# A change to a kernel

A Trainium2 kernel in Tile. Each change is traced through the code before it is run; then its result is given, and at the end why.

## The inputs

From the reference program:

~~~python
D_MODEL = 1024
BATCH = 1
SEQ = 512
DEPTH = 2
WINDOWS = (128, 512, 2048)
DILATIONS = (1, 4, 16)
N_GROUPS = 3
HEADS_PER_GROUP = 8
HEAD_DIM = 128
N_ATTN_HEADS = N_GROUPS * HEADS_PER_GROUP
ATTN_OUT_WIDTH = HEADS_PER_GROUP * HEAD_DIM
QKV_WIDTH = N_GROUPS * 3 * HEADS_PER_GROUP * HEAD_DIM
NUM_BUCKETS = 32
MAX_DISTANCE = 2048
LRU_WIDTH = D_MODEL
LRU_BLOCKS = 4
LRU_BLOCK_WIDTH = LRU_WIDTH // LRU_BLOCKS
LRU_CONV_WIDTH = 4
LRU_C = 8.0
D_FF = 3 * D_MODEL
FFN_CONV_WIDTH = 3
RMS_EPS = 1e-6
NEG_INF = -1e30
N_ATTN_LAYERS = (DEPTH + 1) // 2
N_LRU_LAYERS = DEPTH // 2
kernel_name = "hybrid_dilated_attn_rglru_convffn"
_drawn_inputs = setup_inputs
def setup_inputs(seed: int = 0) -> dict:
    key = jax.random.key(seed)
    ks = jax.random.split(key, 32)
    f32 = jnp.float32
    nrm = lambda k, shape, s: jax.random.normal(k, shape, f32) * s
    gain = lambda k: 1.0 + 0.05 * jax.random.normal(k, (DEPTH, D_MODEL), f32)
    a_target = jax.random.uniform(ks[20], (N_LRU_LAYERS, LRU_WIDTH), f32, 0.9, 0.999)
    p = a_target ** (1.0 / LRU_C)
    lam = jnp.log(p) - jnp.log1p(-p)
    return {
        "x": nrm(ks[0], (BATCH, SEQ, D_MODEL), 1.0),
        "norm_mix_pre": gain(ks[1]),
        "norm_mix_post": gain(ks[2]),
        "norm_ffn_pre": gain(ks[3]),
        "norm_ffn_post": gain(ks[4]),
        "rel_bias": nrm(ks[5], (NUM_BUCKETS, N_ATTN_HEADS), 0.5),
        "attn_w_qkv": nrm(ks[6], (N_ATTN_LAYERS, D_MODEL, QKV_WIDTH), D_MODEL ** -0.5),
        "attn_w_o": nrm(ks[7], (N_ATTN_LAYERS, ATTN_OUT_WIDTH, D_MODEL), ATTN_OUT_WIDTH ** -0.5),
        "lru_w_in": nrm(ks[8], (N_LRU_LAYERS, D_MODEL, 2 * LRU_WIDTH), D_MODEL ** -0.5),
        "lru_conv_w": nrm(ks[9], (N_LRU_LAYERS, LRU_CONV_WIDTH, LRU_WIDTH), LRU_CONV_WIDTH ** -0.5),
        "lru_conv_b": nrm(ks[10], (N_LRU_LAYERS, LRU_WIDTH), 0.02),
        "lru_ga_w": nrm(ks[11], (N_LRU_LAYERS, LRU_BLOCKS, LRU_BLOCK_WIDTH, LRU_BLOCK_WIDTH), LRU_BLOCK_WIDTH ** -0.5),
        "lru_ga_b": nrm(ks[12], (N_LRU_LAYERS, LRU_BLOCKS, LRU_BLOCK_WIDTH), 0.02),
        "lru_gx_w": nrm(ks[13], (N_LRU_LAYERS, LRU_BLOCKS, LRU_BLOCK_WIDTH, LRU_BLOCK_WIDTH), LRU_BLOCK_WIDTH ** -0.5),
        "lru_gx_b": nrm(ks[14], (N_LRU_LAYERS, LRU_BLOCKS, LRU_BLOCK_WIDTH), 0.02),
        "lru_lambda": lam,
        "lru_w_out": nrm(ks[15], (N_LRU_LAYERS, LRU_WIDTH, D_MODEL), LRU_WIDTH ** -0.5),
        "ffn_w_up": nrm(ks[16], (DEPTH, D_MODEL, 2 * D_FF), D_MODEL ** -0.5),
        "ffn_conv_w": nrm(ks[17], (DEPTH, FFN_CONV_WIDTH, 2 * D_FF), FFN_CONV_WIDTH ** -0.5),
        "ffn_conv_b": nrm(ks[18], (DEPTH, 2 * D_FF), 0.02),
        "ffn_w_down": nrm(ks[19], (DEPTH, D_FF, D_MODEL), D_FF ** -0.5),
    }
def setup_inputs(seed=0):
    import zlib
    import numpy as np
    out = dict(_drawn_inputs(seed))
    spreads = {}
    factors = {'lru_ga_b': 28.589, 'lru_gx_b': 8.0}
    for name, (base, spread) in spreads.items():
        noise = np.random.default_rng([zlib.crc32(name.encode()), seed]).standard_normal(out[name].shape)
        drawn = base * np.exp(spread * noise) if base else spread * noise
        out[name] = __import__('jax').numpy.asarray(drawn.astype(out[name].dtype))
    for name, factor in factors.items():
        out[name] = (out[name] * factor).astype(out[name].dtype)
    return out
~~~

## The kernel

This version passes the check below. Parts that the changes do not touch are left out, as marked.

~~~python
import math
from contextlib import ExitStack
import numpy as np
import concourse.bass as bass
import concourse.tile as tile
from concourse import mybir
from concourse.masks import make_identity
from concourse._compat import with_exitstack
F32 = mybir.dt.float32
F32R = mybir.dt.float32r
I32 = mybir.dt.int32
AF = mybir.ActivationFunctionType
ALU = mybir.AluOpType
AX = mybir.AxisListType
P = 128
S = 512
D = 1024
KD = D // P
HEADS = 8
HD = 128
D_FF = 3 * D
EPS = 1e-6
NEG = -1e30
BUCKETS = 32
MAX_DISTANCE = 2048
SCALE = HD**-0.5
TOE = 384
W_UNITS = 8
RAW_BUFS = 3
GEN_BUFS = 29
TOE_BUFS = 2
CP_PAD = 8
WARM = 14
SHORT_ORDER = [
    ([0, 1], [0, 1, 2]), ([0], [3]), ([2, 3], [0]), ([1], [3]), ([2, 3], [1]), ([2], [2, 3]), ([3], [2, 3]),
]
LAST_ORDER = [
    ([0, 1], [0, 1, 2]), ([2], [0]), ([0], [3]), ([1], [3]), ([3], [0]), ([2, 3], [1]), ([2], [2, 3]), ([3], [2, 3]),
]
VALUE_STEPS = [("l", 1, 1), ("l", 2, 0), ("l", 2, 1), ("l", 3, 0), ("l", 3, 1), ("s", 0, 0)]
VALUE_STEPS += [("s", 0, 2), ("s", 0, 3), ("s", 1, 0), ("s", 1, 1), ("s", 1, 2), ("s", 1, 3)]
def _bucket(dist):
    max_exact = BUCKETS // 2
    d = np.maximum(dist, 1).astype(np.float64)
    large = max_exact + (
        np.log(d / max_exact) / np.log(MAX_DISTANCE / max_exact) * (BUCKETS - max_exact)
    ).astype(np.int32)
    large = np.minimum(large, BUCKETS - 1)
    return np.where(dist < max_exact, dist, large).astype(np.int32)
def _layout_constants():
    onehot = np.zeros((BUCKETS + 1, 3, TOE), np.float32)
    j = np.arange(TOE)
    n0, n1 = 255 - j, 127 - j
    rows = [
        np.where((n0 >= 0) & (n0 <= 128), _bucket(np.clip(n0, 0, 128)), BUCKETS),
        np.where((n1 >= 0) & (n1 <= 127), _bucket(np.clip(n1, 0, 127) * 4), BUCKETS),
        np.where((n1 >= 0) & (n1 <= 127) & (n1 % 4 == 0), _bucket(np.clip(n1, 0, 127) // 4 * 16), BUCKETS),
    ]
    for g in range(3):
        onehot[rows[g], g, j] = 1.0
    p = np.arange(P)
    e = np.zeros((P, 4, P), np.float32)
    for a in range(4):
        e[p, a, 32 * a + p // 4] = 1.0
    back = (p[:, None] % 32 == p[None, :] // 4).astype(np.float32)
    block = (p[:, None] // 32 == np.arange(4)[None, :]).astype(np.float32)
    res = (p[:, None] % 4 == np.arange(4)[None, :]).astype(np.float32)
    return {"c_onehot": onehot, "c_e": e, "c_back": back, "c_res": np.concatenate([res, block], 1)}
@with_exitstack
# ... lines 70 to 98 left out
):
    nc = tc.nc
    ctx.enter_context(tc.manual_schedule())
    cp = ctx.enter_context(tc.tile_pool(name="cp", bufs=1))
    twice = cp.tile([P, CP_PAD], F32, tag="pad", name="pad")
    htp = ctx.enter_context(tc.tile_pool(name="htp", bufs=1))
    wp = ctx.enter_context(tc.tile_pool(name="wp", bufs=W_UNITS))
    gp = ctx.enter_context(tc.tile_pool(name="gp", bufs=GEN_BUFS))
    sp = ctx.enter_context(tc.tile_pool(name="sp", bufs=8))
    pp = ctx.enter_context(tc.tile_pool(name="pp", bufs=8, space=bass.MemoryType.PSUM))
    dp = ctx.enter_context(tc.tile_pool(name="dp", bufs=1, space=bass.MemoryType.DRAM))
    uid = [0]
    def nm(s):
        uid[0] += 1
        return f"{s}{uid[0]}"
    def gen(dt=F32, s="g"):
        return gp.tile([P, 512], dt, tag="g", name=nm(s))
    def psum(s="ps"):
        return pp.tile([P, 512], F32, tag="ps", name=nm(s))
    def small(cols, s="s"):
        return sp.tile([P, cols], F32, tag=f"s{cols}", name=nm(s))
    mm = nc.tensor.matmul
    ident = cp.tile([P, P], F32, tag="ident", name="ident")
    make_identity(nc, ident)
    xs_sb = []
    def load_x(t, cuts=1):
        xt = htp.tile([P, D], F32, tag="x", name=nm("x"), bufs=4)
        n = D // cuts
        for i in range(cuts):
            c = slice(i * n, (i + 1) * n)
            nc.sync.dma_start(xt[:, c], x[0, t * P : (t + 1) * P, c])
        return xt
    def gains(*srcs, eng=nc.gpsimd):
        g = cp.tile([P, 2, D], F32, tag="gain", name=nm("gain"))
        for i, (src, layer) in enumerate(srcs):
            row = src[layer]
            eng.dma_start(g[:, i, :], bass.AP(tensor=row.tensor, offset=row.offset, ap=[[0, P], [1, D]]))
        return [g[:, i, :] for i in range(2)]
    def split(hi, lo, raw):
        nc.scalar.activation(hi, raw, AF.Copy)
        nc.vector.tensor_tensor(lo, raw, hi.bitcast(F32), op=ALU.subtract)
    plan = []
    state = {"dma": 0, "cv": 0, "live": 0, "next": 0, "read": 0, "hold": False}
    raws, units, pieces = {}, {}, []
    sides, first_tiles = [], []
    total = {}
    def parts_of(kind, raw):
        if kind == "feat":
            return [raw[:, :, m * P : (m + 1) * P] for m in range(2)]
        if kind == "held":
            total["held"] = raw
            return []
        if kind in ("value", "sum0", "sum"):
            return [raw[:, 2 * i : 2 * i + 2, :] for i in range(2)]
        if kind == "rows":
            return [raw[:, i : i + 1, :] for i in range(2)]
        return [raw]
    def pump(limit=2, now=False):
        for _ in range(limit):
            while not pieces and state["cv"] < state["dma"]:
                i = state["cv"]
                pieces.extend((i, j, u) for j, u in enumerate(parts_of(plan[i][0], raws.pop(i))))
                state["cv"] += 1
            if pieces and state["live"] < W_UNITS:
                i, j, raw = pieces.pop(0)
                last = not pieces
                if plan[i][0] in ("sum0", "sum"):
                    raw = added(plan[i][0], j, raw)
                    if last:
                        state["read"] += 1 + (plan[i][0] == "sum0")
                        last = False
                hi, lo = (
                    wp.tile([P] + list(raw.shape[1:]), F32R, tag=t, name=nm("w" + t)) for t in ("hi", "lo")
                )
                if i < 2 or now:
                    low_parts()
                    h = raw.shape[1] // 2
                    cuts = [(slice(None), slice(0, h)), (slice(None), slice(h, 2 * h))]
                    if raw.shape[1] == 1:
                        cuts = [(slice(None), slice(0, 1), slice(n, n + 512)) for n in (0, 512)]
                    for c in cuts:
                        split(hi[c], lo[c], raw[c])
                    state["read"] += last
                else:
                    nc.scalar.activation(hi, raw, AF.Copy)
                    low_parts()
                    late.append((i, j, lo, raw, hi, last))
                units[i, j] = (hi, lo)
                state["live"] += 1
            loads()
    late = []
    def low_parts():
        for _, _, lo, raw, hi, last in late:
            nc.vector.tensor_tensor(lo, raw, hi.bitcast(F32), op=ALU.subtract)
            state["read"] += last
        late.clear()
    def added(kind, j, raw):
        if kind == "sum0" and j == 0:
            total["sum"] = cp.tile([P, 4, 512], F32, tag="gain", name=nm("sum"))
        h = slice(2 * j, 2 * j + 2)
        part = total["sum"][:, h, :]
        nc.vector.tensor_tensor(part, total["held"][:, h, :] if kind == "sum0" else part, raw, op=ALU.add)
        return part
    def loads():
        while state["dma"] < len(plan) and state["dma"] - state["read"] < RAW_BUFS:
            load()
    def load():
        i = state["dma"]
        kind, kd, cols, srcs = plan[i]
        raw = wp.tile([P, kd, cols], F32, tag="raw", name=nm("raw"), bufs=RAW_BUFS)
        at = 0
        for src, n in srcs:
            if i < 2:
                for k in (0, 2):
                    nc.sync.dma_start(raw[:, k : k + 2, :], src[:, k : k + 2, :])
            else:
                nc.sync.dma_start(raw[:, :, at : at + n] if kd == 4 and cols == 512 else raw[:, at : at + n, :], src)
            at += n
        raws[i] = raw
        state["dma"] += 1
    def chunk():
        i = state["next"]
        state["next"] += 1
        return i
    def take(i, j):
        while (i, j) not in units:
            before = state["live"]
            pump(1, True)
            assert before != state["live"]
        if any((i, j) == key[:2] for key in late):
            low_parts()
        return units[i, j]
    def done(n=1):
        state["live"] -= n
    def side(steps, delay=1, late=False):
        sides.append([delay, steps, late])
    def tick():
        run_sides(False)
        if not state["hold"]:
            pump(1 if state["live"] >= W_UNITS - 2 else 2)
        else:
            low_parts()
            loads()
        run_sides(True)
    def run_sides(late):
        for s in list(sides):
            if s[2] != late:
                continue
            s[0] -= 1
            if s[0] <= 0:
                try:
                    s[0] = next(s[1])
                except StopIteration:
                    sides.remove(s)
    def drain():
        while sides:
            tick()
    def w_cols(w, c0):
        plan.append(("feat", KD, 256, [(w[:, c0 : c0 + 256].rearrange("(k p) c -> p k c", p=P), KD)]))
    def w_value(w, *cuts):
        for i in range(2):
            rows = w[i * 512 : (i + 1) * 512, :]
            plan.append(
                ("value", 4, 512, [(rows[:, c0 : c0 + n].rearrange("(k p) c -> p k c", p=P), n) for c0, n in cuts])
            )
    def w_quarter(kind, w, i, cuts):
        rows = w[i * 512 : (i + 1) * 512, :]
        plan.append(
            (kind, 4, 512, [(rows[:, c0 : c0 + n].rearrange("(k p) c -> p k c", p=P), n) for c0, n in cuts])
        )
    def w_rows(w, r0):
        plan.append(("rows", 2, D, [(w[r0 : r0 + 256, :].rearrange("(k p) c -> p k c", p=P), 2)]))
    PASSES = [(0, 0), (0, 1), (1, 0)]
    def mm3(dst, l, r, start, stop):
        for n, (a, b) in enumerate(PASSES):
            mm(dst, l[a], r[b], start=start and n == 0, stop=stop and n == 2)
    def rms(parts, before=None, after=None):
        ss, b, v, y, q = small(2), small(1), small(1), small(1), small(1)
        for i, h in enumerate(parts):
            junk = gen(s="junk")
            nc.scalar.activation(junk, h, AF.Square, accum_out=ss[:, i : i + 1])
            if i == 0:
                if before:
                    before()
                nc.vector.tensor_scalar(b, ss[:, 0:1], 1.0 / D, EPS, op0=ALU.mult, op1=ALU.add)
        if after:
            after()
        nc.scalar.activation(y, ss[:, 1:2], AF.Sqrt, scale=1.0 / D, bias=b)
        nc.vector.scalar_tensor_tensor(v, ss[:, 1:2], 1.0 / D, b, op0=ALU.mult, op1=ALU.add)
# ... lines 288 to 291 left out
    def root_table():
        one = small(1)
        nc.scalar.activation(one, ident[:, 0:1], AF.Sqrt)
    def halves(ap):
        return [ap[:, 0:512], ap[:, 512:1024]]
    def new_hT():
        return tuple(htp.tile([P, KD, S], F32R, tag=f"hT{i}", name=nm(f"hT{i}")) for i in range(2))
    def prenorm(t, hT, g, wait):
        xh, gh = halves(xs_sb[t]), halves(g)
        xs = [gen(s="xs") for _ in range(2)]
        def gained(i):
            nc.vector.tensor_tensor(xs[i], xh[i], gh[i], op=ALU.mult)
        y, q = rms(xh, lambda: gained(0), lambda: gained(1))
        for i in range(2):
            nc.vector.tensor_scalar(xs[i], xs[i], y, q, op0=ALU.mult, op1=ALU.mult)
        yield wait
        transposed(t, xs, hT)
    def transposed(t, xs, hT, parts=(0, 1)):
        for i in parts:
            ps = psum("tr")
            for k in range(4):
                nc.tensor.transpose(ps[:, k * P : (k + 1) * P], xs[i][:, k * P : (k + 1) * P], ident)
            ps3 = ps.rearrange("p (k c) -> p k c", k=4)
            hi = hT[0][:, 4 * i : 4 * i + 4, t * P : (t + 1) * P]
            lo = hT[1][:, 4 * i : 4 * i + 4, t * P : (t + 1) * P]
            nc.scalar.activation(hi, ps3, AF.Copy)
            nc.vector.tensor_tensor(lo, ps3, hi.bitcast(F32), op=ALU.subtract)
    def first_norm(tiles, g):
# ... lines 320 to 333 left out
        nc.vector.tensor_scalar(b, ss, -0.5 / D, -0.5 * EPS, op0=ALU.mult, op1=ALU.add)
        yield xs
        nc.vector.scalar_tensor_tensor(v, s1, -0.5 / D, b, op0=ALU.mult, op1=ALU.add)
        nc.scalar.activation(y, v, AF.Sqrt, scale=-2.0)
# ... lines 338 to 344 left out
        for j, t in enumerate(tiles):
            for i, h in enumerate(halves(xs_sb[t])):
                nc.vector.scalar_tensor_tensor(
                    xs[t][i], h, y[:, j : j + 1], halves(g)[i], op0=ALU.mult, op1=ALU.mult
                )
        yield xs
    def postnorm(t, banks, g, final):
        xh, gh = halves(xs_sb[t]), halves(g)
        u = [gen(s="post") for _ in range(2)]
        def gained(i):
            nc.vector.tensor_tensor(u[i], banks[i], gh[i], op=ALU.mult)
        y, q = rms(banks, lambda: gained(0), lambda: gained(1))
        nc.vector.tensor_tensor(y, y, q, op=ALU.mult)
        for i in range(2):
            nc.vector.scalar_tensor_tensor(xh[i], u[i], y, xh[i], op0=ALU.mult, op1=ALU.add)
            if final:
                nc.sync.dma_start(out[0, t * P : (t + 1) * P, i * 512 : (i + 1) * 512], xh[i])
    def norms(t, banks, post_g, pre_g, hT):
        state["hold"] = t >= 2
        postnorm(t, banks, post_g, hT is None)
        if hT is not None:
            yield from prenorm(t, hT, pre_g, 3 if t == 3 else 4)
        if t == 3:
            state["hold"] = False
    def feat(W, hT, dst, n0, n1):
        for k in range(KD):
            mm3(
                dst[:, n0:n1],
                [w[:, k, :] for w in W],
                [h[:, k, n0:n1] for h in hT],
                k == 0,
                k == KD - 1,
            )
    def feat_tiles(n, hT, sink, halves=False):
        if halves:
            ids = [chunk() for _ in range(n)]
            W = {}
            banks = [psum() for _ in range(2 * n)]
            for hf in range(2):
                for j in range(2 * n):
                    if not hf:
                        W[j] = take(ids[j // 2], j % 2)
                    feat(W[j], hT, banks[j], hf * 256, hf * 256 + 256)
                    if hf:
                        done()
                        sink(j, banks[j])
                    tick()
            return
        for c in range(n):
            i = chunk()
            for m in range(2):
                ps = psum()
                feat(take(i, m), hT, ps, 0, S)
                done()
                sink(2 * c + m, ps)
                tick()
    def rows_proj(nchunks, act, order, post, pre):
        A = {}
        seq = []
        for _, cs in order:
            seq += [k for c in cs for k in (2 * c, 2 * c + 1) if k not in seq]
        def prep(n):
            for k in seq[:n]:
                a = None if k in A else act(k)
                if a:
                    A[k] = a
        def run():
            return rows_run(nchunks, A, prep, seq, order, post, pre)
        return prep, run
    def rows_run(nchunks, A, prep, seq, order, post, pre):
        post_g, pre_g = gains(*[g for g in (post, pre) if g is not None])
        hT = new_hT() if pre is not None else None
        W, banks = {}, {}
        left = {}
        uses = {k: 8 for k in range(2 * nchunks)}
        root_table()
        for tiles, chunks in order:
            for c in chunks:
                if c not in W:
                    i = chunk()
                    W[c] = (i, 0), (i, 1)
                last = len(tiles) == 1
                if last:
                    prep(seq.index(2 * c) + 4)
                    loop = [[(tiles[0], i, kk) for i in range(2) for kk in range(2)]]
                else:
                    loop = [[(t, i, kk) for t in tiles for i in range(2)] for kk in range(2)]
                for n, part in enumerate(loop):
                    prep(seq.index(2 * c + n) + 3)
                    for t, i, kk in part:
                        k = 2 * c + kk
                        if t not in banks:
                            banks[t] = [psum("acc"), psum("acc")]
                            left[t] = [2 * nchunks, 2 * nchunks]
                        mm3(
                            banks[t][i],
                            [a[:, t * P : (t + 1) * P] for a in A[k]],
                            [v[:, 0, i * 512 : (i + 1) * 512] for v in take(*W[c][kk])],
                            left[t][i] == 2 * nchunks,
                            left[t][i] == 1,
                        )
                        left[t][i] -= 1
                        uses[k] -= 1
                        if not uses[k]:
                            done()
                    for t in tiles:
                        if left[t] == [0, 0]:
                            side(norms(t, banks[t], post_g, pre_g, hT))
                    tick()
        return hT
    def act_split(srcs):
        def f(k):
            if isinstance(srcs, dict) and k not in srcs:
                return None
            hi, lo = gen(F32R, "ahi"), gen(F32R, "alo")
            split(hi, lo, srcs[k])
            return hi, lo
        return f
    def columns(parts):
        n = sum(c for _, c in parts)
        st = gen(s="st")
        at = 0
        for src, c in parts:
            nc.gpsimd.dma_start(st[at : at + c, :P], src)
            at += c
        ps = psum("cols")
        nc.tensor.transpose(ps[:, :n], st[:n, :P], ident[:n, :n])
        res = cp.tile([P, n], F32, tag=f"cols{n}", name=nm("cols"), bufs=4 if n == 96 else 1)
        nc.vector.tensor_copy(res, ps[:, :n])
        return res
    ffn_cols, lru_cols = {}, []
    def feature_columns():
        v = lambda r: r.rearrange("(j p) -> j p", p=P)
        v2 = lambda r: r.rearrange("n (j p) -> (n j) p", p=P)
        cl = columns(
            [(v(lru_conv_w[0, k]), 8) for k in range(4)]
            + [(v(lru_conv_b[0]), 8), (v2(lru_ga_b[0]), 8), (v2(lru_gx_b[0]), 8), (v(lru_lambda[0]), 8)]
        )
        lam = cl[:, 56:64]
        la, z, sv, s2, qv = (small(8) for _ in range(5))
        c8 = cp.tile([P, 8], F32, tag="c8", name="c8")
        nc.vector.scalar_tensor_tensor(z, lam, -1.0, lam, op0=ALU.mult, op1=ALU.min)
        nc.scalar.activation(z, z, AF.Exp)
        nc.vector.tensor_scalar(sv, z, 2.0, None, op0=ALU.add)
        nc.vector.reciprocal(sv, sv)
        nc.vector.tensor_tensor(sv, sv, z, op=ALU.mult)
        nc.vector.tensor_tensor(s2, sv, sv, op=ALU.mult)
        nc.vector.tensor_scalar(qv, s2, 1.0 / 17.0, None, op0=ALU.mult)
        for n in (15, 13, 11, 9, 7, 5, 3):
            nc.vector.scalar_tensor_tensor(qv, qv, 1.0 / n, s2, op0=ALU.add, op1=ALU.mult)
        nc.vector.scalar_tensor_tensor(qv, qv, 1.0, sv, op0=ALU.add, op1=ALU.mult)
        nc.vector.tensor_scalar(la, lam, 0.0, 8.0, op0=ALU.min, op1=ALU.mult)
        nc.vector.scalar_tensor_tensor(c8, qv, -16.0, la, op0=ALU.mult, op1=ALU.add)
        nc.vector.tensor_scalar(cl[:, 56:64], c8, -1.0, None, op0=ALU.mult)
        nc.vector.tensor_scalar(twice, c8, 2.0, None, op0=ALU.mult)
        lru_cols.extend([cl, c8])
        yield 1
        for layer in range(2):
            cw, cb = ffn_conv_w[layer], ffn_conv_b[layer]
            ca = columns([(v(cw[0]), 48), (v(cw[1]), 48)])
            cc = columns([(v(cw[2]), 48), (v(cb), 48)])
            ffn_cols[layer] = (ca, cc)
            yield 1
    def ffn(layer, hT, post, pre):
        ca, cc = ffn_cols[layer]
        def conv(ps, j):
            u = gen(s="u")
            nc.scalar.activation(
                u, ps, AF.Identity, scale=cc[:, j : j + 1], bias=cc[:, 48 + j : 49 + j]
            )
            for d, wc in ((1, ca[:, 48 + j : 49 + j]), (2, ca[:, j : j + 1])):
                nc.vector.scalar_tensor_tensor(
                    u[:, d:], ps[:, : S - d], wc, u[:, d:], op0=ALU.mult, op1=ALU.add
                )
            return u
        gv = []
        def sink(b, ps, j):
            m = b % 2
            if b < 2:
                u = conv(ps, 2 * j + m)
                nc.scalar.activation(u, u, AF.Gelu_apprx_tanh)
                gv.append(u)
            else:
                u = conv(ps, 24 + 2 * j + m)
                nc.vector.tensor_tensor(gv[2 * j + m], gv[2 * j + m], u, op=ALU.mult)
# ... lines 530 to 532 left out
        for j in range(12):
            if j == 11:
                prep(3)
            feat_tiles(2, hT, lambda b, ps: sink(b, ps, j), j == 0)
        return run()
    def attention(hT, post, pre):
        e_sb = gen(s="e")
        back = cp.tile([P, P], F32, tag="back", name="back")
        res2 = cp.tile([P, 8], F32, tag="res", name="res")
        res, block = res2[:, 0:4], res2[:, 4:8]
        rowv = [dp.tile([8, TOE], F32, name=f"rowv{g}") for g in range(3)]
        skew = [dp.tile([8, P, TOE], F32, name=f"skew{g}") for g in range(3)]
        def biases():
            rb = cp.tile([BUCKETS + 1, 24], F32, tag="rb", name="rb")
            nc.gpsimd.memset(rb, NEG)
            nc.gpsimd.dma_start(rb[:BUCKETS, :], rel_bias)
            ohs = [gen(s="oh") for _ in range(3)]
            for g in range(3):
                nc.gpsimd.dma_start(ohs[g][: BUCKETS + 1, :TOE], c_onehot[:, g, :])
            yield 1
            for g in range(3):
                bv = gen(s="bv")
                ps = psum("bv")
                mm(ps[:8, :TOE], rb[:, g * 8 : (g + 1) * 8], ohs[g][: BUCKETS + 1, :TOE], start=True, stop=True)
                nc.vector.tensor_copy(bv[:8, :TOE], ps[:8, :TOE])
                nc.gpsimd.dma_start(rowv[g], bv[:8, :TOE])
                nc.gpsimd.dma_start(
                    skew[g],
                    bass.AP(tensor=rowv[g].tensor, offset=rowv[g].offset, ap=[[TOE, 8], [0, P], [1, TOE]]),
                )
                yield 3
            nc.gpsimd.dma_start(e_sb, c_e.rearrange("p a u -> p (a u)"))
            nc.gpsimd.dma_start(back, c_back)
            nc.gpsimd.dma_start(res2, c_res)
            yield 1
            yield from feature_columns()
        def toeplitz(dst, g, h, n):
            o = skew[g].offset + h * P * TOE + 127
            nc.gpsimd.dma_start(dst, bass.AP(tensor=skew[g].tensor, offset=o, ap=[[TOE - 1, P], [1, n]]))
        vrows = []
        st0 = cp.tile([P, 4, 2, 8], F32, tag="st0", name="st0")
        o0 = []
        def qk(ps, scale, permute):
            o = gen(s="qk")
            dst = o.rearrange("p (r u) -> p r u", r=4) if permute else o
            src = ps.rearrange("p (u r) -> p r u", r=4) if permute else ps
            if scale is not None:
                nc.scalar.activation(dst, src, AF.Copy, scale=scale)
            else:
                nc.vector.tensor_copy(dst, src)
            return o
        def values(vs):
            ids = [chunk(), chunk()]
            banks = {}
            begin = first_tiles[0] if first_tiles else None
            for t in range(4):
                if begin and t < 2:
                    begin(t)
                banks[t] = psum("v")
                for u in range(4):
                    W = take(ids[u // 2], u % 2)
                    steps = [(k, a, b) for k in (2 * u, 2 * u + 1) for a, b in PASSES]
                    if begin and t == 0:
                        steps.sort(key=lambda s: PASSES.index(s[1:]))
                    for k, a, b in steps:
                        mm(
                            banks[t],
                            hT[a][:, k, t * P : (t + 1) * P],
                            W[b][:, k % 2, :],
                            start=(k, a, b) == (0, 0, 0),
                            stop=(k, a, b) == (KD - 1, 1, 0),
                        )
                    if t == 3 and u % 2:
                        done(2)
                if begin and t == 0:
                    continue
                if begin and t == 1:
                    begin(2)
                for u in (0, 1) if begin and t == 1 else (t,):
                    o = gen(s="v")
                    nc.scalar.activation(o, banks[u], AF.Copy)
                    vs.append(o)
                tick()
        def sums(n):
            def cut(i, j, h):
                return hT[h][:, 4 * i : 4 * i + 4, j * 256 : (j + 1) * 256]
            made, run = {}, []
            terms_of = {
                3: [((1, 1), 1), ((0, 1), -1)],
                2: [((0, 0), 1)],
                4: [((1, 0), -1)],
                1: [((0, 1), 1), ((0, 0), -1)],
            }
            def make(*names):
                for name in names:
                    if name in (3, 1):
                        run[:] = [gp.tile([P, 4, 256], F32, tag="run", name=nm("run"), bufs=1)]
                    hi, lo = (htp.tile([P, 4, 256], F32R, tag="x", name=nm("T"), bufs=4) for _ in range(2))
                    made[name] = hi, lo
                    r = run[0]
                    parts = [(cut(*ij, x).bitcast(F32), sg) for ij, sg in terms_of[name] for x in range(2)]
                    if name in (3, 1):
                        (a, _), (b, _) = parts[:2]
                        nc.vector.tensor_tensor(r, a, b, op=ALU.add)
                        parts = parts[2:]
                    for a, sg in parts:
                        nc.vector.tensor_tensor(r, r, a, op=ALU.add if sg > 0 else ALU.subtract)
                    nc.scalar.activation(hi, r, AF.Copy)
                    yield 1
                    nc.vector.tensor_tensor(lo, r, hi.bitcast(F32), op=ALU.subtract)
                    yield 1
            return made, make
        def product(banks, act):
            i = chunk()
            for j in range(2):
                W = take(i, j)
                for u in range(2):
                    for k in range(2):
                        for n, (a, b) in enumerate(PASSES):
                            mm(
                                banks[u],
                                act(a)[:, 2 * j + k, u * P : (u + 1) * P],
                                W[b][:, k, :],
                                start=(j, k, n) == (0, 0, 0),
                                stop=(j, k, n) == (1, 1, 2),
                            )
                done()
        def value_steps(p0):
            vds = [dp.tile([S, 512], F32, name=f"vrows{p0 + i}") for i in range(2)]
            vrows.extend(vds)
            T, make = sums(p0)
            def block(i, j):
                return lambda a: hT[a][:, 4 * i : 4 * i + 4, j * 256 : (j + 1) * 256]
            def total_of(name):
                return lambda a: T[name][a]
            def two():
                return [psum("vq") for _ in range(2)]
            def out(p, s, tiles):
                for u in range(2):
                    t = 2 * s + u
                    nc.sync.dma_start(vds[p][t * P : (t + 1) * P, :], tiles[u])
            def each(dst, a, b, op):
                for u in range(2):
                    nc.vector.tensor_tensor(dst[u], a[u], b[u], op=op)
            def steps():
                q = two()
                c = [gen(s="c") for _ in range(2)]
                product(q, block(0, 0))
                for u in range(2):
                    nc.scalar.activation(c[u], q[u], AF.Copy)
                q = two()
                product(q, block(1, 0))
                o = [gen(s="v") for _ in range(2)]
                each(o, c, q, ALU.add)
                out(0, 0, o)
                side(make(3, 2), late=True)
                yield
                chunk()
                q = two()
                y = [gen(s="y") for _ in range(2)]
                product(q, total_of(3))
                each(y, c, q, ALU.add)
                side(make(4), late=True)
                yield
                q = two()
                product(q, total_of(2))
                each(y, q, y, ALU.subtract)
                each(c, q, c, ALU.subtract)
                side(make(1), late=True)
                yield
                q = two()
                product(q, block(1, 1))
                each(c, q, c, ALU.subtract)
                yield
                q = two()
                product(q, total_of(4))
                o = [gen(s="v") for _ in range(2)]
                each(o, y, q, ALU.subtract)
                out(1, 0, o)
                yield
                chunk()
                q = two()
                product(q, total_of(1))
                each(y, y, q, ALU.add)
                each(c, c, q, ALU.subtract)
                out(1, 1, y)
                out(0, 1, c)
                yield
            return steps()
        def by_residue(vd, vs):
            for r in range(4):
                o = gen(s="vp")
                nc.sync.dma_start(o, vd.rearrange("(u r) c -> r u c", r=4)[r])
                vs.append(o)
        def qk_sink(q, k, permute):
            def f(b, ps):
                (q if b % 4 < 2 else k).append(qk(ps, SCALE if b % 4 < 2 else None, permute))
            return f
        def vtile(vs, t, part):
            return vs[t][:, part * P : (part + 1) * P]
        def scores(dst, ps, bias, mx):
            nc.vector.tensor_tensor_reduce(
                dst, ps, bias, scale=1.0, scalar=3 * NEG, op0=ALU.add, op1=ALU.max, accum_out=mx
            )
        def local(h, hh, q, k, v):
            T = gp.tile([P, 256], F32, tag="toe", name=nm("toe"), bufs=TOE_BUFS)
            toeplitz(T, 0, h, 256)
            L = [gen(s="L") for _ in range(2)]
            Sp = [psum("S") for _ in range(2)]
            mx = small(4)
            for a in range(4):
                o = (a % 2) * 256
                lo, k0 = (P, 0) if a == 0 else (0, (a - 1) * P)
                mm(Sp[a // 2][:, o + lo : o + 256], q[hh][:, a * P : (a + 1) * P], k[hh][:, k0 : (a + 1) * P],
                   start=True, stop=True)
            for a in range(4):
                o = (a % 2) * 256
                lo = P if a == 0 else 0
                scores(L[a // 2][:, o + lo : o + 256], Sp[a // 2][:, o + lo : o + 256], T[:, lo:], mx[:, a : a + 1])
            neg = small(4)
            nc.vector.tensor_scalar(neg, mx, -1.0, None, op0=ALU.mult)
            nc.vector.tensor_copy(st0[:, :, 0, h], mx)
            for a in range(4):
# ... lines 756 to 758 left out
                nc.scalar.activation(ls, ls, AF.Exp, bias=neg[:, a : a + 1], accum_out=st0[:, a, 1, h : h + 1])
            yield 3
            blocks = [(a, j) for a in range(4) for j in range(2) if a or j]
            pts = {}
            for c in range(2):
# ... lines 764 to 773 left out
                for n, b in enumerate(grp):
                    pts[b] = pt[:, n * P : (n + 1) * P]
            yield 1
            po = psum("O")
            for a in range(4):
# ... lines 779 to 783 left out
            od = dp.tile([P, 512], F32, name=f"o0d{h}")
            nc.sync.dma_start(od, o)
            o0.append(od)
        def strided(h, hh, qks, v, ahead=None):
# ... lines 788 to 792 left out
            def exps(L, neg, gi):
                for r in range(4):
                    c = slice(r * P, (r + 1) * P)
                    nc.scalar.activation(
                        L[:, c], L[:, c], AF.Exp, bias=neg[:, r : r + 1],
                        accum_out=s12[:, 4 * gi + r : 4 * gi + r + 1],
                    )
            for gi in range(2):
                q, k = qks[gi]
                T = gp.tile([P, 256], F32, tag="toe", name=nm("toe"), bufs=TOE_BUFS)
                toeplitz(T[:, :P], gi + 1, h, P)
                ps = psum("S")
                for r in range(4):
                    c = slice(r * P, (r + 1) * P)
                    mm(ps[:, c], q[hh][:, c], k[hh][:, c], start=True, stop=True)
                L = gen(s="L")
                for r in range(4):
# ... lines 810 to 812 left out
                if ahead and not gi:
                    n1 = small(4)
                    nc.vector.tensor_scalar(n1, mx[:, 0:4], -1.0, None, op0=ALU.mult)
                    exps(L, n1, 0)
                    yield 1
            M, nM, den, rden, w = small(4), small(4), small(4), small(4), small(8)
            c0, c1 = w[:, 0:4], w[:, 4:8]
            nc.vector.tensor_tensor(M, mx[:, 0:4], mx[:, 4:8], op=ALU.max)
            nc.vector.tensor_tensor(M, M, st1[:, 0, h, :], op=ALU.max)
            nc.vector.tensor_scalar(nM, M, -1.0, None, op0=ALU.mult)
            nc.vector.tensor_tensor(c0, st1[:, 0, h, :], M, op=ALU.subtract)
            if ahead:
# ... lines 825 to 829 left out
            exps(Ls[1], nM, 1)
            yield 1
            nc.vector.tensor_tensor(den, c0, st1[:, 1, h, :], op=ALU.mult)
            if ahead:
# ... lines 834 to 848 left out
            )
            yield 2 if ahead else 3
            pts = []
            for L in Ls:
# ... lines 853 to 859 left out
            pc = psum("c0")
            mm(pc[:, :16], back, cb, start=True, stop=True)
            cm, cn = small(16), small(4)
            nc.vector.tensor_tensor(
# ... lines 864 to 868 left out
            nc.vector.tensor_tensor(o3, o3, cn.unsqueeze(2).to_broadcast([P, 4, P]), op=ALU.mult)
            yield 2 if ahead else 4
            po = psum("O")
            for r in range(4):
                c = slice(r * P, (r + 1) * P)
                for gi in range(2):
                    mm(po[:, c], vtile(v, r, 2 * gi + hh), pts[gi][:, c], start=gi == 0, stop=gi == 1)
            pt0 = psum("OT")
            for a in range(4):
                c = slice(a * P, (a + 1) * P)
                nc.tensor.transpose(pt0[:, c], ow[:, c], ident)
            o = gen(s="oT")
            nc.scalar.activation(o.rearrange("p (u r) -> p r u", r=4), po.rearrange("p (r u) -> p r u", r=4), AF.Copy)
            nc.vector.tensor_tensor(o, o, pt0, op=ALU.add)
            oT[h] = o
        st1_box, oT = [], {}
        def regroup():
            sel = gen(s="sel")
            nc.vector.tensor_tensor(
                sel[:, :256].rearrange("p (m r) -> p m r", r=4),
                st0.rearrange("p a s h -> p (a s h)").unsqueeze(2).to_broadcast([P, 64, 4]),
                res.unsqueeze(1).to_broadcast([P, 64, 4]),
                op=ALU.mult,
            )
            yield 1
            pst = psum("st")
            for a in range(4):
                mm(pst[:, :64], e_sb[:, a * P : (a + 1) * P], sel[:, a * 64 : (a + 1) * 64], start=a == 0, stop=a == 3)
            st1 = cp.tile([P, 2, 8, 4], F32, tag="st1", name="st1")
            nc.vector.tensor_copy(st1.rearrange("p s h r -> p (s h r)"), pst[:, :64])
            st1_box.append(st1)
        build = biases()
        next(build)
        def one(g):
            yield next(g)
        def value_all():
            for p0 in (0, 2):
                yield from value_steps(p0)
        steps = value_all()
        def step(*at):
            if at in VALUE_STEPS:
                next(steps)
                tick()
        for hp in range(4):
            q, k = [], []
            if hp % 2 == 0:
                v = []
                values(v)
            if hp == 0:
                first_tiles.clear()
                side(build)
            sink = qk_sink(q, k, False)
            for j in range(2):
                feat_tiles(1, hT, lambda m, ps: sink(2 * j + m, ps))
                step("l", hp, j)
            for hh in range(2):
                side(local(2 * hp + hh, hh, q, k, v), 1 + hh)
        side(regroup(), 4)
        prep, run = rows_proj(4, act_split(oT), LAST_ORDER, post, pre)
        for hp in range(4):
            qs, ks, v = [], [], []
            last = hp == 3
            sink = qk_sink(qs, ks, True)
            heads = []
            for j in range(4):
                if j == 3:
                    by_residue(vrows[hp], v)
                if j == 1 and last:
                    prep(2)
                if j == 2 and last:
                    both = [(qs[:2], ks[:2])]
                    heads = [strided(6 + hh, hh, both, v, True) for hh in range(2)]
                    for hh, g in enumerate(heads):
                        side(one(g), 1 + hh)
                feat_tiles(1, hT, lambda m, ps: sink(2 * j + m, ps))
                step("s", hp, j)
            if last:
                both.append((qs[2:], ks[2:]))
                for hh, g in enumerate(heads):
                    next(g)
                    side(g, 1 + hh)
                prep(4)
                for t in range(4):
                    xs_sb[t] = load_x(t)
            else:
                both = [(qs[2 * g : 2 * g + 2], ks[2 * g : 2 * g + 2]) for g in range(2)]
                for hh in range(2):
                    side(strided(2 * hp + hh, hh, both, v), 1 + hh)
        return run()
    def lru(hT, post, pre):
        cl, c8 = lru_cols
        xb, xs = [], []
        def conv(ps, j):
            u = gen(s="xb")
            nc.scalar.activation(u, ps, AF.Identity, scale=cl[:, 24 + j : 25 + j], bias=cl[:, 32 + j : 33 + j])
            for d in (1, 2, 3):
                wc = cl[:, (3 - d) * 8 + j : (3 - d) * 8 + j + 1]
                nc.vector.scalar_tensor_tensor(
                    u[:, d:], ps[:, : S - d], wc, u[:, d:], op0=ALU.mult, op1=ALU.add
                )
            hi, lo = gen(F32R, "xhi"), gen(F32R, "xlo")
            split(hi, lo, u)
            xb.append(u)
            xs.append((hi, lo))
        hs, rs, gb = [], {}, []
        def gates(n):
            W = take(chunk(), 0)
# ... lines 976 to 993 left out
        def decay(ns):
# ... lines 995 to 1003 left out
            for j in js:
                a, th, sq = at[j]
                nc.vector.scalar_tensor_tensor(th, sq, 1.0, th, op0=ALU.add, op1=ALU.mult)
                nc.vector.tensor_scalar(th, th, 0.0, None, op0=ALU.max)
            pump(1)
            for j in js:
# ... lines 1010 to 1016 left out
        def gate(j):
            if j < len(hs) and j < len(gb):
                nc.vector.tensor_tensor(hs[j], hs[j], gb[j], op=ALU.mult)
        def gate_out(j2):
            def f(m, ps):
                u = gen(s="gb")
                nc.scalar.activation(u, ps, AF.Gelu_apprx_tanh)
                gb.append(u)
                gate(len(gb) - 1)
            feat_tiles(1, hT, f)
        feat_tiles(2, hT, lambda j, ps: conv(ps, j), True)
        feat_tiles(1, hT, lambda m, ps: conv(ps, 4 + m))
        gates(0)
        feat_tiles(1, hT, lambda m, ps: conv(ps, 6 + m))
        for n in (1, 2, 3):
            gates(n)
# ... lines 1033 to 1041 left out
    qkv, w_in = attn_w_qkv[0], lru_w_in[0]
    def quarters(p0):
        def q(kind, i, f):
            return kind, qkv, i, [(g * 3 * D + 2 * D + (p0 + f) * 256, 256) for g in (1, 2)]
        return [
            [q("value", 0, 0), q("value", 1, 0)],
            [q("held", 0, 0), q("sum0", 0, 1)],
            [q("sum", 1, 1)],
            [q("sum", 1, 0)],
            [q("value", 1, 1)],
            [q("held", 0, 1), q("sum0", 1, 1)],
        ]
    parts = iter(quarters(0) + quarters(2))
    def value_part(*at):
        if at in VALUE_STEPS:
            for q in next(parts):
                w_quarter(*q)
    for hp in range(4):
        if hp % 2 == 0:
            w_value(qkv, (2 * D + hp * 256, 512))
        for j in range(2):
            w_cols(qkv, j * D + hp * 256)
            value_part("l", hp, j)
    for hp in range(4):
        for c, (g, j) in enumerate(((1, 0), (1, 1), (2, 0), (2, 1))):
            w_cols(qkv, g * 3 * D + j * D + hp * 256)
            value_part("s", hp, c)
    for c in range(4):
        w_rows(attn_w_o[0], c * 256)
# ... lines 1071 to 1085 left out
    def warm_up():
        one, ps = gen(F32R, "one"), psum("warm")
        nc.vector.memset(one.bitcast(F32), 1.0)
        for _ in range(WARM):
            mm(ps, one[:, :P], one, start=True, stop=True)
    hT = new_hT()
    warm_up()
# ... lines 1093 to 1101 left out
    def start(t):
        if t == 0:
            next(norm_of[0])
            xs = next(norm_of[0])
            pump(1)
            transposed(0, xs[0], hT, (0,))
            pump(1)
            transposed(0, xs[0], hT, (1,))
            pump(1)
            next(norm_of[1])
            pump(1)
        elif t == 1:
            transposed(1, next(norm_of[1])[1], hT)
            next(norm_of[2])
        else:
            xs = next(norm_of[2])
            transposed(2, xs[2], hT)
            transposed(3, xs[3], hT)
# ... lines 1120 to 1122 left out
    hT = lru(hT, (norm_mix_post, 1), (norm_ffn_pre, 1))
    ffn(1, hT, (norm_ffn_post, 1), None)
    drain()
_INS = [
# ... lines 1127 to 1130 left out
def kernel(**inputs):
    import numpy as _np
    import concourse.bacc as _bacc
    import concourse.tile as _tile
    from concourse import mybir as _mybir
    from concourse.bass_utils import run_bass_kernel_spmd as _run
    nc = _bacc.Bacc("TRN2", target_bir_lowering=False, num_devices=1, dynamic_dma_scratch_size=8192)
    arrays, args = {}, []
    consts = _layout_constants()
    for name, value in [(n, inputs[n]) for n in _INS] + list(consts.items()):
        a = _np.ascontiguousarray(value)
        arrays[f"in_{name}_dram"] = a
        args.append(nc.dram_tensor(f"in_{name}_dram", a.shape, _mybir.dt.from_np(a.dtype), kind="ExternalInput").ap())
    args.append(nc.dram_tensor("out_0_dram", (1, S, D), _mybir.dt.float32, kind="ExternalOutput").ap())
# ... lines 1145 to 1149 left out
~~~

## The check

Each version is built for the chip and then run in the instruction-level simulator with its race detector on. The run must end, and the outputs must be finite and agree with the reference within bounds. A version can fail by a data race, a semaphore race, a deadlock, NaN or inf, wrong values, a read of memory that it has not written, or a refusal by the build. The simulator fills memory that was never written with NaN and refuses most reads of bytes that still belong to an earlier tile. Tile gives a tile its slot at its first write; tiles of one tag take their slots in the order in which the code first writes them, while other ready work may be reordered; a deadlock over slots is found when the kernel is built. The race detector takes semaphore waits and drains, with what follows from them, as order. Queue order serves between TensorE's matmuls and transposes, except in the row-tile case below; on another engine it does not order a compute instruction's write after an earlier compute instruction's read, whatever the distance. It also counts as data races, when nothing orders them, two engines on one PSUM bank and 32-partition quadrant, reads included; two matmuls from different row tiles of one tiling mode into one bank and quadrant; and two Pool instructions in which different Q7 cores both read or both write the same 16 partitions, the cores being counted from each operand's start partition. A wait on an engine's compute instruction covers its earlier compute instructions. Most reads of SBUF or PSUM bytes last written under another tensor's name are refused, padding included.

## Change 1, to the kernel above

~~~diff
--- before.py
+++ after.py
@@ -138,7 +138,7 @@
         nc.scalar.activation(hi, raw, AF.Copy)
         nc.vector.tensor_tensor(lo, raw, hi.bitcast(F32), op=ALU.subtract)
     plan = []
-    state = {"dma": 0, "cv": 0, "live": 0, "next": 0, "read": 0, "hold": False}
+    state = {"dma": 0, "cv": 0, "live": 0, "next": 0, "read": 0, "rows": False, "hold": False}
     raws, units, pieces = {}, {}, []
     sides, first_tiles = [], []
     total = {}
@@ -236,7 +236,7 @@
         run_sides(False)
         if not state["hold"]:
             pump(1 if state["live"] >= W_UNITS - 2 else 2)
-        else:
+        if state["rows"]:
             low_parts()
             loads()
         run_sides(True)
@@ -418,6 +418,7 @@
         left = {}
         uses = {k: 8 for k in range(2 * nchunks)}
         root_table()
+        state["rows"] = True
         for tiles, chunks in order:
             for c in chunks:
                 if c not in W:
@@ -451,6 +452,7 @@
                         if left[t] == [0, 0]:
                             side(norms(t, banks[t], post_g, pre_g, hT))
                     tick()
+        state["rows"] = False
         return hT
     def act_split(srcs):
         def f(k):
@@ -569,7 +571,7 @@
         def toeplitz(dst, g, h, n):
             o = skew[g].offset + h * P * TOE + 127
             nc.gpsimd.dma_start(dst, bass.AP(tensor=skew[g].tensor, offset=o, ap=[[TOE - 1, P], [1, n]]))
-        vrows = []
+        vrows = {}
         st0 = cp.tile([P, 4, 2, 8], F32, tag="st0", name="st0")
         o0 = []
         def qk(ps, scale, permute):
@@ -657,9 +659,9 @@
                                 stop=(j, k, n) == (1, 1, 2),
                             )
                 done()
-        def value_steps(p0):
+        def value_steps(p0, after=None):
             vds = [dp.tile([S, 512], F32, name=f"vrows{p0 + i}") for i in range(2)]
-            vrows.extend(vds)
+            vrows.update({p0: vds[0], p0 + 1: vds[1]})
             T, make = sums(p0)
             def block(i, j):
                 return lambda a: hT[a][:, 4 * i : 4 * i + 4, j * 256 : (j + 1) * 256]
@@ -685,7 +687,6 @@
                 o = [gen(s="v") for _ in range(2)]
                 each(o, c, q, ALU.add)
                 out(0, 0, o)
-                side(make(3, 2), late=True)
                 yield
                 chunk()
                 q = two()
@@ -717,8 +718,10 @@
                 each(c, c, q, ALU.subtract)
                 out(1, 1, y)
                 out(0, 1, c)
+                if after:
+                    after()
                 yield
-            return steps()
+            return (lambda: side(make(3, 2), late=True)), steps()
         def by_residue(vd, vs):
             for r in range(4):
                 o = gen(s="vp")
@@ -902,12 +905,16 @@
         def one(g):
             yield next(g)
         def value_all():
-            for p0 in (0, 2):
-                yield from value_steps(p0)
+            ready, second = value_steps(2)
+            begin, first = value_steps(0, ready)
+            begin()
+            yield
+            yield from first
+            yield from second
         steps = value_all()
         def step(*at):
             if at in VALUE_STEPS:
-                next(steps)
+                next(steps, None)
                 tick()
         for hp in range(4):
             q, k = [], []
@@ -917,6 +924,8 @@
             if hp == 0:
                 first_tiles.clear()
                 side(build)
+            if hp == 1:
+                next(steps)
             sink = qk_sink(q, k, False)
             for j in range(2):
                 feat_tiles(1, hT, lambda m, ps: sink(2 * j + m, ps))
~~~

### Trace

1. The diff, in order.
- `state` gains `"rows": False`.
- `tick`: the `else:` around `low_parts()`/`loads()` becomes `if state["rows"]:`. It touches tags `hi`, `lo`, `raw` and the counter `read`.
- `rows_run` sets the flag after `root_table()` and clears it before `return hT`.
- `vrows` becomes a dict, filled with keys `p0`, `p0 + 1`.
- `value_steps(p0, after=None)` no longer queues `make(3, 2)` in its first step. It returns a lambda for that plus the generator, and calls `after()` at its end.
- `value_all` builds pair 2 first, then pair 0, calls `begin()`, yields, and runs both.
- `step` uses `next(steps, None)`, and `next(steps)` is added at `hp == 1`. These last hunks touch tag `x` (4 slots), tag `run` (1 slot) and the DRAM tiles `vrows0..3`.

2. Does the number of `next` calls still match the yields? `steps()` yields six times, so two pairs give 12, plus the bare `yield` makes 13. The calls are one at `hp == 1` and twelve for `VALUE_STEPS`. The first call runs `begin()` and stops at the bare yield. `("l",1,1)` then runs pair 0's first step, `("s",0,0)` its sixth, `("s",0,2)` pair 2's first and `("s",1,3)` its sixth. Every product therefore stands where it stood. The default `None` is never used.

3. Do the weights still match? `chunk()` is called inside `product` and explicitly at the second and sixth steps, to skip the `held` entries. `parts` still lists `quarters(0) + quarters(2)`. Building pair 2's generator early executes no `chunk()`, because the body of a generator does not run until `next`. The pairing of plan entry and product is unchanged.

4. Is each `vrows` key present and written before its read? Both `value_steps` calls run at the `next` of `hp == 1`, so keys 0..3 exist. `by_residue(vrows[hp], v)` stands before the `feat_tiles` of `j == 3`. For `hp` 0, `out(0, 0, o)` and `out(0, 1, c)` cover all four row tiles by `("s",0,0)`. For `hp` 1, `out(1, 0, o)` and `out(1, 1, y)` are also issued by then. For `hp` 2 and 3, pair 2 ends at `("s",1,3)`. The names follow `p0 + i`, so creation order swaps no contents. The DMAs go through tiles Tile tracks, so the read waits for the completed writes; the Trainium skill's page on DMA requires that wait, since the same queue would not order them.

5. First trip of the moved `make(3, 2)`. At `hp == 1`, `side(..., late=True)` has delay 1. Then `feat_tiles(1)` ticks twice for `j = 0`: tick 1 writes the run tile and T3 hi, tick 2 writes T3 lo. For `j = 1`, tick 3 adds the (0,0) quarter and writes T2 hi, tick 4 writes T2 lo. The first product step follows, and T3 is read one step later, at `("l",2,0)`. The source `hT` was complete once `values` finished at `hp` 0. Both terms come from there: `cut(1,1)` plus `cut(0,1)` with signs, all written.

6. Does T3/T2 find free `x` slots that early? The four slots held `xs_sb` tiles. Their last readers are the norms driven by `start`, which `values` calls at `hp == 0`; part of `first_norm` is left out, but the printed `begin(2)` takes the final `xs` of `norm_of[2]` and transposes tiles 2 and 3. `first_tiles.clear()` follows before `hp == 1`. `xs_sb` is reloaded only at the last strided pair. The four T tiles take four released slots.

7. Middle trip, over pair 0. `side(make(4))` in the second step comes after `product(q, total_of(3))`, so T4 takes T3's slots. `side(make(1))` comes after `product(q, total_of(2))`, so T1 takes T2's. The moved side for pair 0 has ended by then, so `run[0]` holds T3 plus (0,0), which T4 needs to subtract (1,0). The arithmetic is as before.

8. Last trip of the moved piece: pair 2's `make(3, 2)` is queued by `after()` in pair 0's sixth step. Could it take a T slot still to be read? T4 was read in the fifth step. T1 is read by `product(q, total_of(1))`, emitted before `after()`. T3' needs T4's slots and T2' needs T1's, so all readers precede the new writers in code and their releases can be reached. `made` and `run` belong to each `sums` call, so no name is overwritten. The single `run` slot was last read by T1 lo, emitted well before, since `make(1)` was queued at `("l",2,1)` and needs two ticks.

9. Is T3' ready when pair 2 reads it? The tick in `step("s",0,0)` writes hi, as late sides run after the pump. The `j = 1` ticks write T3' lo and T2' hi, and the first of `j = 2` writes T2' lo. The read of T3' is at `("s",0,3)`. `make(4)` starts only after that, so it finds `run[0]` settled. For pair 2 the margin grows: earlier only three ticks lay between queueing and reading.

10. `tick`: what changes outside hold? During `rows_run`, each non-hold tick pumps and then emits the pending lows. `low_parts` writes `lo` from `raw` and the `hi` that `pump` has just written; operands and engine are the same. `read += last` now happens sooner, so `load()` may allocate a `raw` slot sooner, but only after the subtraction reading it is emitted. The bound `dma - read < RAW_BUFS` holds. Units still need `live < W_UNITS`, and `done()` comes after the last matmul, so a `lo` first write waits only on earlier instructions.

11. Hold outside rows: the tile 3 norm can keep `hold` true after `rows_run` returns, and such ticks now do neither branch. Can `take` then meet `assert before != state["live"]`? With `live` below `W_UNITS`, that needs `pieces` empty and `cv == dma`, with `late` entries holding `read` back. The last tick of `rows_run` runs with the flag still true: `run_sides(False)` may set `hold`, then `low_parts()` and `loads()` run. So `late` is empty and `dma` is three ahead of `read` unless the plan has ended. During hold, new conversions come from `take` through `pump(1, True)`, whose branch does `split` at once, adds to `read`, and ends with `loads()`. Any other printed `pump` also ends with `loads()`, and its `now` form flushes `late` when a piece is available. For a `feat` entry of two pieces, the second raises `read` and loads the next. `cv` stays behind `dma`, so the assertion is not met.

12. Does a unit get read with its low part unwritten during those quiet ticks? `take` tests `any((i, j) == key[:2] for key in late)` and flushes. That closes it. In `gates` and `decay`, which are partly left out, the printed `take(chunk(), 0)` and `pump(1)` use the same paths.

13. Space and hardware rules: no tile, shape or pool count is new. `htp` `x` remains 4 slots of 4096 bytes per partition, `run` one slot. No PSUM allocation moves. The moved compute operations are VectorE adds and subtractions and ScalarE copies between SBUF tiles, with unchanged partition start 0, so the quadrant rule of the Trainium skill's VectorE page is kept.

14. Weighing: no fault was followed to a failure. The riskiest new access is pair 2's T3'/T2' writing into `x` slots right after pair 0's last product; the position of `after()` behind `product(q, total_of(1))` closes it. Second is the quiet hold tick, closed by the flush in the last rows tick and by `take`. The forecast is that the version passes.

Verdict before the run: it passes the check (chance of passing: 93 in 100).

### Result

The version passed the check. It also gave the right result on a Trainium2 chip.

## Why change 1 passed

A near version produced NaN or inf:

~~~text
NonfiniteError: vrows2_579 has 32768 nan elements, 50%
~~~

From that version to this one:

~~~diff
--- before.py
+++ after.py
@@ -139,5 +139,5 @@
         nc.vector.tensor_tensor(lo, raw, hi.bitcast(F32), op=ALU.subtract)
     plan = []
-    state = {"dma": 0, "cv": 0, "live": 0, "next": 0, "read": 0, "hold": False}
+    state = {"dma": 0, "cv": 0, "live": 0, "next": 0, "read": 0, "rows": False, "hold": False}
     raws, units, pieces = {}, {}, []
     sides, first_tiles = [], []
@@ -237,4 +237,5 @@
         if not state["hold"]:
             pump(1 if state["live"] >= W_UNITS - 2 else 2)
+        if state["rows"]:
             low_parts()
             loads()
@@ -418,4 +419,5 @@
         uses = {k: 8 for k in range(2 * nchunks)}
         root_table()
+        state["rows"] = True
         for tiles, chunks in order:
             for c in chunks:
@@ -451,4 +453,5 @@
                             side(norms(t, banks[t], post_g, pre_g, hT))
                     tick()
+        state["rows"] = False
         return hT
     def act_split(srcs):
@@ -569,5 +572,5 @@
             o = skew[g].offset + h * P * TOE + 127
             nc.gpsimd.dma_start(dst, bass.AP(tensor=skew[g].tensor, offset=o, ap=[[TOE - 1, P], [1, n]]))
-        vrows = []
+        vrows = {}
         st0 = cp.tile([P, 4, 2, 8], F32, tag="st0", name="st0")
         o0 = []
@@ -659,5 +662,5 @@
         def value_steps(p0, after=None):
             vds = [dp.tile([S, 512], F32, name=f"vrows{p0 + i}") for i in range(2)]
-            vrows.extend(vds)
+            vrows.update({p0: vds[0], p0 + 1: vds[1]})
             T, make = sums(p0)
             def block(i, j):
~~~

The change builds pair 2's generator before pair 0's: `ready, second = value_steps(2)` comes first, so that `ready` can be given to pair 0 as `after`. Anything filled at construction is therefore filled in the order 2, 3, 0, 1.

`vrows.update({p0: vds[0], p0 + 1: vds[1]})` keeps the reader's index tied to the pair.

The near version had `vrows.extend(vds)` on a list, so `vrows[0]` was the DRAM tile `vrows2`. Its first reader is `by_residue(vrows[hp], v)` at `hp == 0`, before the `feat_tiles` of `j == 3`. Up to there pair 2 has run one step, at `("s", 0, 2)`, whose `out(0, 0, o)` writes rows 0 to 255 of 512. A residue read takes 128 rows of 512 columns, 65536 elements. Half of its rows lie in the unwritten part: 64 x 512 = 32768, the count and the 50% that the message gives for `vrows2_579`.

The deciding rule is from the check: the simulator fills memory that was never written with NaN. Tile orders a read after the writes made so far, but cannot supply one that the code issues later. The wrong index would read another head pair's tile, half of it not yet written, on a chip too; the near version was not run there. The other differing lines, with `state["rows"]`, only set in which ticks `low_parts()` and `loads()` run; they move no `out` call and no index. In the kernel before the change, `for p0 in (0, 2)` constructed the pairs in index order, so `extend` was right.

The trace in hindsight. The forecast was right. Step 4 decided it: it follows keys 0 to 3 to their `out` calls and says creation order swaps no contents, which is exactly the near version's fault. The closing step ranks the tag `x` slots as riskiest instead; step 8's order of readers before `after()` is sound. Recounted: 13 yields against 13 `next` calls, four ticks for T3 and T2, three ticks of the old margin, 4096 bytes per `x` slot. Steps 6, 11 and 12 lean partly on code with lines left out (`first_norm`, `gates`, `decay`). The pass settles their doubts over slots, the assertion and unwritten low parts for this schedule.

To carry over. When a change reorders the construction of generators or helpers, check every list that they append to as they are built: an index used elsewhere must still reach the same tile, and that tile's writes must be issued before the read.
